# A change to a kernel

A Trainium2 kernel in Tile. Each change is traced through the code before it is run; then its result is given, and at the end why.

## The inputs

From the reference program:

~~~python
D_MODEL = 2048
BATCH = 1
SEQ = 256
DEPTH = 1
HEAD_DIM = 128
NSA_HEADS = 8
NSA_KV_HEADS = 2
CMP_LEN = 32
CMP_STRIDE = 16
CMP_HIDDEN = 2 * HEAD_DIM
SEL_BLOCK = 64
SEL_TOP_N = 16
NSA_WINDOW = 512
NSA_Q_CHUNK = 64
SWA_HEADS = 8
SWA_KV_HEADS = 2
SWA_WINDOW = 128
MOBA_HEADS = 8
MOBA_KV_HEADS = 2
MOBA_BLOCK = 256
MOBA_TOP_K = 3
MOBA_Q_CHUNK = 16
BAND_BLOCK = 128
N_BUCKETS = 32
BUCKET_MAX_DIST = 128
TOTAL_HEADS = NSA_HEADS + SWA_HEADS + MOBA_HEADS
N_BRANCHES = 3
MIX_WIDTH = NSA_HEADS * HEAD_DIM
D_FF = 4 * D_MODEL
RMS_EPS = 1e-6
NEG_INF = -1e30
FORCE_SCORE = 1e30
TINY = 1e-30
SPLIT_POINTS = tuple(int(v) for v in np.cumsum(SPLIT_SIZES)[:-1])
D_IN = sum(SPLIT_SIZES)
MEM_LEN = 256
EPS = 1e-6
POOL_WINDOWS = (2, 4, 8, 16)
POOL_GROUP_DIM = D_MODEL // 8
POOL_DIM = POOL_GROUP_DIM * len(POOL_WINDOWS)
HGRN_DK = 128
HGRN_DV = 128
HGRN_HEADS = D_MODEL // 256
HGRN_DIM = HGRN_HEADS * HGRN_DK
MIX_DIM = POOL_DIM + HGRN_DIM
IN_DIM = POOL_DIM + 4 * HGRN_DIM
def setup_inputs(seed=0):
    out = dict(first_inputs(seed))
    for name, value in second_inputs(seed + 1).items():
        if name != "x":
            out[name + "_2"] = value
    return out
def setup_inputs(seed=0):
    import zlib
    import numpy as np
    out = dict(_drawn_inputs(seed))
    spreads = {}
    factors = {'cmp_pos': 2.849,
     'swa_sinks': 8.0,
     'norm_mix': 7.232,
     'pool_scale_2': 3.863,
     'hgrn_norm_2': 8.0,
     'norm_xattn_2': 6.613,
     'norm_mem_2': 4.675,
     'norm_final_2': 7.973,
     'norm_mlp': 3.277,
     'norm_ffn_2': 8.0}
    for name, (base, spread) in spreads.items():
        noise = np.random.default_rng([zlib.crc32(name.encode()), seed]).standard_normal(out[name].shape)
        drawn = base * np.exp(spread * noise) if base else spread * noise
        out[name] = jnp.asarray(drawn.astype(out[name].dtype))
    for name, factor in factors.items():
        out[name] = (out[name] * factor).astype(out[name].dtype)
    return out
~~~

## The kernel

This version passes the check below. Parts that the changes do not touch are left out, as marked.

~~~python
import math
from contextlib import ExitStack
import numpy as np
import concourse.bass as bass
import concourse.tile as tile
from concourse import mybir
F32 = mybir.dt.float32
F32R = mybir.dt.float32r
I32 = mybir.dt.int32
U8 = mybir.dt.uint8
AF = mybir.ActivationFunctionType
ALU = mybir.AluOpType
AX = mybir.AxisListType
PSUM = bass.MemoryType.PSUM
DRAM = bass.MemoryType.DRAM
D = 2048
S = 256
P = 128
HD = 128
KK = 2
CB = 512
EPS = 1e-6
TINY = 1e-30
NEG = -1e30
N_LEVELS = 8
def _blocks(w, cols=None):
    w = np.asarray(w)
    k, n = w.shape
    w = w.reshape(k // (P * KK), KK, P, n // CB, CB)
    return np.ascontiguousarray(w.transpose(3, 0, 2, 1, 4))
def _col(v):
    v = np.asarray(v).reshape(-1)
    return np.ascontiguousarray(v.reshape(-1, P).T)
def _nat(x):
    return np.ascontiguousarray(np.asarray(x).reshape(2, P, -1).transpose(1, 0, 2))
def _trans(x):
    x = np.asarray(x).reshape(S, -1).T
    return np.ascontiguousarray(x.reshape(-1, P, S).transpose(1, 0, 2))
def _bucket(dist):
    n = np.maximum(dist, 0)
    ratio = np.log(np.maximum(n, 1).astype(np.float32) / np.float32(16)) / np.float32(math.log(8.0))
    large = np.minimum(16 + (ratio * np.float32(16)).astype(np.int32), 31)
    return np.where(n < 16, n, large)
# ... lines 44 to 78 left out
    band = np.zeros((4, S, S), f)
# ... lines 80 to 82 left out
        band[g] = ((d >= 0) & (d < w)).astype(f) / cnt[None, :] - (d == 0).astype(f)
# ... lines 84 to 88 left out
def _prepare(i):
# ... lines 90 to 105 left out
    w1 = g["cmp_w1"][0].reshape(2, 8, 4, P, 256)
# ... lines 107 to 126 left out
    a["router"] = np.ascontiguousarray(r.reshape(16, P, 20).transpose(1, 0, 2))
    a["w_gate"] = np.stack([_blocks(g["w_gate_2"][0, e])[0] for e in range(16)])
    a["w_up"] = np.stack([_blocks(g["w_up_2"][0, e])[0] for e in range(16)])
    a["w_down"] = np.stack([_blocks(g["w_down_2"][0, e]) for e in range(16)])
    a.update(_constants())
    return a
class Operand:
    def __init__(self, alloc, kt, name, n=S):
        self.per = 1024 // n
        self.hi = [alloc([self.per, n], F32R, name + "h") for _ in range(kt // self.per)]
        self.lo = [alloc([self.per, n], F32R, name + "l") for _ in range(kt // self.per)]
    def at(self, k, ts):
        g, j = divmod(k, self.per)
        return self.hi[g][:, j, ts], self.lo[g][:, j, ts]
    def group(self, k0, n, ts):
        g, j = divmod(k0, self.per)
        return self.hi[g][:, j:j + n, ts], self.lo[g][:, j:j + n, ts]
def tile_model(ctx, tc, A, out, dbg=None, upto=99):
    nc = tc.nc
    sb = ctx.enter_context(tc.tile_pool(name="sb", bufs=1))
    ps = ctx.enter_context(tc.tile_pool(name="ps", bufs=1, space=PSUM))
    dr = ctx.enter_context(tc.tile_pool(name="dr", bufs=1, space=DRAM))
    V, SC, G, T = nc.vector, nc.scalar, nc.gpsimd, nc.tensor
    N_RAW, N_HI, N_LO, N_S4, N_S2 = 6, 3, 3, 33, 9
    def s4(shape, dt=F32, name="s4"):
        return sb.tile([P] + shape, dt, tag="S4", bufs=N_S4, name=name)
    def s2(shape, dt=F32, name="s2"):
        assert int(np.prod(shape)) <= 512
        return sb.tile([P] + shape, dt, tag="S2", bufs=N_S2, name=name)
    def tiny(shape, dt=F32, name="tn", bufs=16):
        assert int(np.prod(shape)) <= 8
        return sb.tile([P] + shape, dt, tag="tiny", bufs=bufs, name=name)
    def keep(shape, name, dt=F32, p=P):
        return sb.tile([p] + shape, dt, tag="k_" + name, name=name)
    def const(name, eng=None, dt=F32):
        a = A[name]
        t = sb.tile(list(a.shape), dt, tag="k_" + name, name=name)
        (eng or nc.gpsimd).dma_start(t, a)
        return t
    def acc(name="acc"):
        return ps.tile([P, CB], F32, tag="acc", bufs=4, name=name)
    def misc(name="ms", dt=F32):
        return ps.tile([P, CB], dt, tag="ms", bufs=4, name=name)
    def bc(ap, n):
        return ap.unsqueeze(len(ap.shape)).to_broadcast(list(ap.shape) + [n])
    def row_all(name, off, n):
        a = A[name]
        return bass.AP(tensor=a.tensor, offset=a.offset + off, ap=[[0, P], [1, n]])
    def dump(name, ap):
        if dbg is not None and name in dbg:
            nc.sync.dma_start(dbg[name], ap)
    def wtile(src, shape, eng=None):
        raw = sb.tile([P] + shape, F32, tag="raw", bufs=N_RAW, name="raw")
        (eng or nc.sync).dma_start(raw, src)
        hi = sb.tile([P] + shape, F32R, tag="whi", bufs=N_HI, name="whi")
        SC.copy(hi, raw)
        lo = sb.tile([P] + shape, F32R, tag="wlo", bufs=N_LO, name="wlo")
        V.tensor_sub(lo, raw, hi.bitcast(F32))
        return hi, lo
    def mm3(o, x, wh, wl, first, last):
        xh, xl = x
        T.matmul(o, xh, wh, start=first, stop=False)
        T.matmul(o, xh, wl, start=False, stop=False)
        T.matmul(o, xl, wh, start=False, stop=last)
    TS = [slice(0, P), slice(P, 2 * P)]
    def dense_block(x, kt, src):
        p = [acc(), acc()]
        for kq in range(kt // KK):
            wh, wl = wtile(src[kq], [KK, CB])
            for k in range(KK):
                kk = kq * KK + k
                for t in range(2):
                    mm3(p[t], x.at(kk, TS[t]), wh[:, k], wl[:, k], kk == 0, kk == kt - 1)
        return p
    def split(dst, src, scale=None):
        h, l = dst
        if scale is None:
            SC.copy(h, src)
            V.tensor_sub(l, src, h.bitcast(F32))
        else:
            SC.mul(h, src, scale)
            V.scalar_tensor_tensor(l, src, scale, h.bitcast(F32), op0=ALU.mult, op1=ALU.subtract)
    def transposed(nat, n=4, mk=None):
        p = (mk or misc)("tp")
        for j in range(n):
            T.transpose(p[:, j * P:(j + 1) * P], nat[:, j * P:(j + 1) * P], ident)
        return p[:, :n * P].rearrange("p (j t) -> p j t", j=n)
    def operand(kt, name):
        return Operand(s4, kt, name)
    def norm_operand(dst, k0, t, nat, gain):
        p = transposed(nat)
        y = s2([4, P], name="gx")
        V.tensor_mul(y, p, bc(gain[:, k0:k0 + 4], P))
        split(dst.group(k0, 4, TS[t]), y)
    def sumsq(ss, t, j, src):
        sq = s2([CB], name="sq")
        SC.activation(sq, src, AF.Square, accum_out=ss[:, t, j:j + 1])
    def rstd_of(ss, n, name, m=2):
        v = keep([m], "rsv" + name)
        V.tensor_reduce(v, ss, op=ALU.add, axis=AX.X)
        return rstd_from(v, n, name, m)
    def rstd_from(v, n, name, m=2):
        r = keep([m], "rsr" + name)
        q = keep([m], "rsq" + name)
        V.tensor_scalar(v, v, 1.0 / n, EPS, op0=ALU.mult, op1=ALU.add)
        G.tensor_tensor(r, v, mhalf[:, 0:1].to_broadcast([P, m]), op=ALU.pow)
        V.tensor_mul(q, r, r)
        V.tensor_mul(q, q, v)
        V.tensor_scalar(q, q, -0.5, 1.5, op0=ALU.mult, op1=ALU.add)
        V.tensor_mul(r, r, q)
        return r
    def times(r, c, name):
        y = keep([r.shape[1]], name)
        V.tensor_scalar(y, r, c, None, op0=ALU.mult)
        return y
    gain1 = const("norm_mix", nc.sync)
    ident = const("c_ident")
# ... lines 244 to 246 left out
    for c in range(4):
        cs = slice(4 * c, 4 * c + 4)
        xt = s4([4, S], name="xt")
        nc.sync.dma_start(xt, A["x_tr"][:, cs])
        V.tensor_mul(xt, xt, bc(gain1[:, cs], S))
        split(h1.group(4 * c, 4, slice(0, S)), xt)
    def gated(tiles, after):
        for tl in tiles:
            flat = tl.rearrange("p a b -> p (a b)") if len(tl.shape) == 3 else tl
            V.tensor_copy(flat[:, 0:1], after)
    def load_nat(name, eng, after=None):
        ts = []
        for nb in range(4):
            x = s4([2, CB], name="xn")
            if after is not None:
                gated([x], after)
            eng.dma_start(x, A[name][:, :, nb * CB:(nb + 1) * CB])
            ts.append(x)
        return ts
    def stats(tiles, name):
        ss = keep([2, 4], "ss" + name)
        for nb in range(4):
            for t in range(2):
                sumsq(ss, t, nb, tiles[nb][:, t])
        return rstd_of(ss, D, name)
    r1 = stats(load_nat("x_nat", nc.gpsimd), "n1")
    rq = times(r1, HD ** -0.5, "rq")
    rh = times(r1, 0.5, "rh")
    relb = const("rel_bias")
    oneh, mrow, brow = [s2([CB], name="b%d" % j) for j in range(3)]
    nc.gpsimd.dma_start(oneh[:32], A["c_onehot"])
    nc.gpsimd.dma_start(mrow[:24], A["c_maskrow"])
    pb = misc("pb")
    T.matmul(pb[:24, :], relb, oneh[:32], start=True, stop=True)
    V.tensor_add(brow[:24], pb[:24, :], mrow[:24])
    bdr = dr.tile([24, CB], F32, name="bdr")
    nc.gpsimd.dma_start(bdr, brow[:24])
    def bias_tile(h0, nh=4, j0=0, n=S):
        b = s4([nh, n], name="bias")
        src = bass.AP(tensor=bdr.tensor, offset=bdr.offset + h0 * CB + 384 - j0 - n, ap=[[1, P], [CB, nh], [1, n]])
        nc.gpsimd.dma_start(b, src)
        return b
    def backward(b, h0, nh, c, n, step=1):
        base = b[:, h0, c:c + 1]
        return bass.AP(tensor=base.tensor, offset=base.offset,
                       ap=[list(base.ap[0]), [b.shape[2], nh], [-step, n]])
    def evac_nat(p, scale, mk=None):
        y = s2([CB], name="nat")
        SC.mul(y, p, scale)
        return y
    def block_T(p, dst, j0, scale):
        for t in range(2):
            tp = transposed(evac_nat(p[t], scale[:, t:t + 1]))
            V.tensor_copy(dst[:, j0:j0 + 4, TS[t]], tp)
    def evac_block(p, scale, name):
        y = s4([2, CB], name=name)
        for t in range(2):
            SC.mul(y[:, t], p[t], scale[:, t:t + 1])
        return y
    W = A["w_in"]
    akT = s4([4, S], name="akT")
    block_T(dense_block(h1, 16, W[0]), akT, 0, r1)
    def q_blocks(w, name):
        qs = []
        for j in range(2):
            q = s4([4, S], name=name)
            block_T(dense_block(h1, 16, w[j]), q, 0, rq)
            qs.append(q)
        return qs
    aqT = q_blocks(W[1:3], "aqT")
# ... lines 317 to 330 left out
    V.tensor_scalar(agate, agate, 0.5, 0.5, op0=ALU.mult, op1=ALU.add)
# ... lines 332 to 352 left out
        pc = acc("pc")
# ... lines 354 to 373 left out
        po = misc("po")
# ... lines 375 to 388 left out
    def probs(qT, h0, kT, bias, t, gate=None, sink=None):
        nh = 4 if t == 0 else 2
        nk = P * (t + 1)
        Ps = []
        for b in range(4 // nh):
            hl = b * nh
            hh = h0 + hl
            sp = misc("sp")
            sv = sp.rearrange("p (h k) -> p h k", h=nh)
            for j in range(nh):
                T.matmul(sv[:, j], qT[:, hl + j, TS[t]], kT[:, :nk], start=True, stop=True)
            L = s2([nh, nk], name="L")
            V.tensor_add(L, sv, backward(bias, hl, nh, nk - 1, nk))
            nm = tiny([nh], name="nm")
            V.tensor_reduce(nm, L, op=ALU.max, axis=AX.X, negate=True)
            if sink is not None:
                V.tensor_tensor(nm, nm, sink[0][:, hh:hh + nh], op=ALU.min)
            sm = tiny([nh], name="sm")
            for j in range(nh):
                SC.activation(L[:, j], L[:, j], AF.Exp, bias=nm[:, j:j + 1], accum_out=sm[:, j:j + 1])
            if sink is not None:
                e = tiny([nh], name="es")
                V.tensor_add(e, sink[1][:, hh:hh + nh], nm)
                SC.activation(e, e, AF.Exp)
                V.tensor_add(sm, sm, e)
            V.tensor_scalar(sm, sm, TINY, None, op0=ALU.max)
            V.reciprocal(sm, sm)
            if gate is not None:
                V.tensor_mul(sm, sm, gate[:, hh:hh + nh])
            V.tensor_mul(L, L, bc(sm, nk))
            Ps.append(L)
        pt = s4([t + 1, CB], name="PT")
        for kb in range(t + 1):
            tp = misc("tp")
            for j in range(4):
                T.transpose(tp[:, j * P:(j + 1) * P], Ps[j // nh][:, j % nh, kb * P:(kb + 1) * P], ident)
            SC.copy(pt[:, kb], tp)
        return pt
    def pv(o, pt, v, t, first, last):
        for kb in range(t + 1):
            T.matmul(o, v[:, kb], pt[:, kb], start=first and kb == 0, stop=last and kb == t)
    def as4(p):
        return p.rearrange("p (j t) -> p j t", j=4)
    biases = [bias_tile(0), bias_tile(4)]
# ... lines 433 to 435 left out
    for t in range(2):
# ... lines 437 to 440 left out
        L = s2([8, 16], name="Lc")
# ... lines 442 to 444 left out
        for kv in range(2):
# ... lines 446 to 450 left out
        V.tensor_reduce(nm, Lv, op=ALU.max, axis=AX.X)
# ... lines 452 to 455 left out
        V.tensor_reduce(sm, Lv, op=ALU.add, axis=AX.X)
        V.tensor_scalar(sm, sm, TINY, None, op0=ALU.max)
# ... lines 458 to 460 left out
        tp = misc("tpc")
        T.transpose(tp[:, :P], L.rearrange("p a b -> p (a b)"), ident)
        V.tensor_copy(ptc[:, t], tp[:, :P])
    for kv in range(2):
        h0 = 4 * kv
        for t in range(2):
            psel = probs(aqT[kv], h0, akT[:, kv], biases[kv], t, gate=agate[:, t, 1:24:3])
            pwin = probs(aqT[kv], h0, akT[:, 2 + kv], biases[kv], t, gate=agate[:, t, 2:24:3])
            o = misc("o")
            pv(o, psel, av[:, :, kv * P:(kv + 1) * P], t, True, False)
            pv(o, pwin, av[:, :, 256 + kv * P:256 + (kv + 1) * P], t, False, False)
            for j in range(4):
                T.matmul(o[:, j * P:(j + 1) * P], Vz[:, h0 + j], ptc[:, t], start=False, stop=j == 3)
            split(bra.group(h0, 4, TS[t]), as4(o))
    if dbg and "bra" in dbg:
        dump_op(nc, dbg["bra"], bra)
    if upto <= 1:
        return
    snk = keep([8], "snk")
    nc.gpsimd.dma_start(snk, row_all("sinks", 0, 8))
    nsnk = keep([8], "nsnk")
    V.tensor_scalar(nsnk, snk, -1.0, None, op0=ALU.mult)
    def plain_branch(w, h_off, name, sink=None):
        p = dense_block(h1, 16, w[0])
        kT = s4([2, S], name=name + "kT")
        v = s4([2, S], name=name + "v")
        for t in range(2):
            y = s2([S], name="nat")
            SC.mul(y, p[t][:, :S], r1[:, t:t + 1])
            SC.mul(v[:, t], p[t][:, S:], r1[:, t:t + 1])
            V.tensor_copy(kT[:, :, TS[t]], transposed(y, 2))
        qT = q_blocks(w[1:3], name + "q")
        op = operand(8, name)
        for kv in range(2):
            bias = bias_tile(h_off + 4 * kv)
            for t in range(2):
                pp = probs(qT[kv], 4 * kv, kT[:, kv], bias, t, sink=sink)
                o = misc("o")
                pv(o, pp, v[:, :, kv * P:(kv + 1) * P], t, True, True)
                split(op.group(4 * kv, 4, TS[t]), as4(o))
        return op
    brb = plain_branch(W[5:8], 8, "brb", sink=(nsnk, snk))
    brc = plain_branch(W[8:11], 16, "brc")
    for n, op in (("brb", brb), ("brc", brc)):
        if dbg and n in dbg:
            dump_op(nc, dbg[n], op)
    if upto <= 2:
        return
    mixed = [s4([2, CB], name="mixed") for _ in range(4)]
    mixT = None
    for m, op in enumerate((bra, brb, brc)):
        if m == 2:
            mixT = operand(16, "mixT")
        for nb in range(4):
            pg = dense_block(h1, 16, W[11 + 4 * m + nb])
            gate = []
            for t in range(2):
                g = s2([CB], name="mg")
                SC.activation(g, pg[t], AF.Tanh, scale=rh[:, t:t + 1])
                gate.append(g)
            py = dense_block(op, 8, A["w_branch"][m, nb])
            for t in range(2):
                if m == 0:
                    V.scalar_tensor_tensor(mixed[nb][:, t], gate[t], 1.0, py[t], op0=ALU.add, op1=ALU.mult)
                else:
                    V.scalar_tensor_tensor(gate[t], gate[t], 1.0, py[t], op0=ALU.add, op1=ALU.mult)
                    V.tensor_add(mixed[nb][:, t], mixed[nb][:, t], gate[t])
# ... lines 528 to 536 left out
    def residual_block(nb, p, ss, h, gain):
        for t in range(2):
            V.tensor_add(x[nb][:, t], x[nb][:, t], p[t])
            finish_block(nb, t, ss, h, gain)
    def finish_block(nb, t, ss, h, gain):
        sumsq(ss, t, nb, x[nb][:, t])
        norm_operand(h, 4 * nb, t, x[nb][:, t], gain)
    def dump_x(name):
        if dbg and name in dbg:
            for nb in range(4):
                nc.sync.dma_start(dbg[name][:, :, nb * CB:(nb + 1) * CB], x[nb])
    ss2 = keep([2, 4], "ss2")
    for nb in range(4):
# ... lines 550 to 554 left out
    def mlp_in(c):
        hid = operand(16, "hid")
        for nb in range(4):
            p = dense_block(h2, 16, A["w_mlp_in"][4 * c + nb])
            for t in range(2):
                y = s2([CB], name="hn")
                SC.activation(y, p[t], AF.Relu, scale=r2[:, t:t + 1])
                V.tensor_mul(y, y, y)
                split(hid.group(4 * nb, 4, TS[t]), transposed(y))
        return hid
    gain3 = const("norm_mix_2")
    h3 = None
    ssa, ssb = keep([2, 4], "ssa"), keep([2, 4], "ssb")
    hids = [mlp_in(0)]
    for c in range(4):
        if c < 3:
            hids.append(mlp_in(c + 1))
        if c == 3:
            h3 = operand(16, "h3")
        for nb in range(4):
            if c == 3:
                gf = s2([CB], name="gf")
                nc.gpsimd.dma_start(gf, row_all("norm_final_row", nb * CB, CB))
            p = dense_block(hids[c], 16, A["w_mlp_out"][c, nb])
            for t in range(2):
                xt = x[nb][:, t]
                V.tensor_add(xt, xt, p[t])
                if c == 3:
                    sumsq(ssa, t, nb, xt)
                    V.tensor_mul(xt, xt, gf)
                    sumsq(ssb, t, nb, xt)
                    norm_operand(h3, 4 * nb, t, xt, gain3)
    ra = rstd_of(ssa, D, "na")
    vb = keep([2], "vb")
    V.tensor_reduce(vb, ssb, op=ALU.add, axis=AX.X)
    V.tensor_mul(vb, vb, ra)
    V.tensor_mul(vb, vb, ra)
    rab = rstd_from(vb, D, "nb")
    V.tensor_mul(rab, rab, ra)
    dump_x("x2")
    if upto <= 5:
        return
    W = A["w_in_2"]
    rab_h = times(rab, 0.5, "rab_h")
    one = keep([1], "one")
    V.memset(one, 1.0)
    lev = s4([8, P], F32R, name="lev")
    lev8 = s2([4, P], F32R, name="lev8")
    for dst, k0 in ((lev, 0), (lev8, 8)):
        n = dst.shape[1]
        raw = s4([n, P], name="levraw")
        gated([raw], rab[:, 0:1])
        nc.gpsimd.dma_start(raw, A["c_levels"][:, k0:k0 + n])
        SC.copy(dst, raw)
    lmask = keep([N_LEVELS, P], "lmask", U8)
    lmf = s4([N_LEVELS, P], name="lmf")
    gated([lmf], rab[:, 0:1])
    nc.gpsimd.dma_start(lmf, A["c_levelmask"])
    V.tensor_copy(lmask, lmf)
    hgn = keep([P], "hgn")
    nc.gpsimd.dma_start(hgn, row_all("hgrn_norm_2", 0, P))
    mixT2 = operand(16, "mixT2")
    def hgrn_half(hb):
        l0, d, lm = [s2([CB], name="lb%d" % j) for j in range(3)]
        nc.gpsimd.dma_start(l0, row_all("hgrn_lb", hb * CB, CB))
        nc.gpsimd.dma_start(d, row_all("hgrn_lb", 1024 + hb * CB, CB))
        V.tensor_sub(d, d, l0)
        V.scalar_tensor_tensor(l0, d, -1.0, d, op0=ALU.mult, op1=ALU.max)
        SC.activation(l0, l0, AF.Exp, scale=-1.0)
        SC.activation(l0, l0, AF.Ln, bias=one)
        V.scalar_tensor_tensor(l0, d, 0.0, l0, op0=ALU.max, op1=ALU.add)
        V.tensor_sub(lm, d, l0)
        def b2(ap):
            return ap.unsqueeze(1).to_broadcast([P, 2, CB])
        f = evac_block(dense_block(h3, 16, W[2 + hb]), rab, "f")
        a = s4([2, CB], name="a")
        b = s4([2, CB], name="b")
        V.scalar_tensor_tensor(a, f, -1.0, f, op0=ALU.mult, op1=ALU.max)
        SC.activation(a, a, AF.Exp, scale=-1.0)
        SC.activation(a, a, AF.Ln, bias=one)
        V.scalar_tensor_tensor(a, f, 0.0, a, op0=ALU.min, op1=ALU.subtract)
        V.tensor_sub(f, a, f)
        V.tensor_add(f, f, b2(lm))
        SC.activation(f, f, AF.Exp)
        V.tensor_add(a, a, b2(d))
        V.scalar_tensor_tensor(b, a, -1.0, a, op0=ALU.mult, op1=ALU.max)
        SC.activation(b, b, AF.Exp, scale=-1.0)
        SC.activation(b, b, AF.Ln, bias=one)
        V.scalar_tensor_tensor(a, a, 0.0, b, op0=ALU.max, op1=ALU.add)
        V.tensor_sub(a, a, b2(l0))
        lf = (s4([2, CB], F32R, name="lfh"), s4([2, CB], F32R, name="lfl"))
        split(lf, a)
        def silu2(p, name):
            y = s4([2, CB], name=name)
            for t in range(2):
                th = s2([CB], name="th")
                SC.activation(th, p[t], AF.Tanh, scale=rab_h[:, t:t + 1])
                SC.mul(y[:, t], p[t], rab[:, t:t + 1])
                V.scalar_tensor_tensor(y[:, t], th, 1.0, y[:, t], op0=ALU.add, op1=ALU.mult)
            return y
        q = silu2(dense_block(h3, 16, W[hb]), "q")
        qT = s4([4, S], name="qT")
# ... lines 657 to 665 left out
        for h in range(4):
# ... lines 667 to 670 left out
            for t in range(2):
                E = s4([8, P], name="E")
# ... lines 673 to 686 left out
                for half in range(2):
                    sp = misc("hs")
                    for j in range(4):
                        l = 4 * half + j
                        lhs, rhs = (kt, qt) if l == 0 else (E[:, l], E[:, l])
                        T.matmul(sp[:, j * P:(j + 1) * P], lhs, rhs, start=True, stop=True)
                    for j in range(4):
                        V.copy_predicated(sc[:, t], lmask[:, 4 * half + j], sp[:, j * P:(j + 1) * P])
            sp = misc("ho")
            T.matmul(sp[:, :P], E0[0][:, 0], E0[1][:, 0], start=True, stop=True)
            V.tensor_copy(sc[:, 2], sp[:, :P])
            po = misc("o")
            T.matmul(po[:, 0:P], sc[:, 0], v[:, 0, hd], start=True, stop=True)
            T.matmul(po[:, P:2 * P], sc[:, 1], v[:, 1, hd], start=True, stop=False)
            T.matmul(po[:, P:2 * P], sc[:, 2], v[:, 0, hd], start=False, stop=True)
            for t in range(2):
                V.tensor_copy(o2[t][:, h], po[:, t * P:(t + 1) * P])
        for t in range(2):
            sq = s2([4, P], name="sq")
# ... lines 706 to 708 left out
            r = rstd_from(vs, P, "h%d%d" % (hb, t), 4)
            V.tensor_mul(o2[t], o2[t], as4(g[:, t]))
            V.tensor_mul(o2[t], o2[t], bc(r, P))
            split(mixT2.group(8 + 4 * hb, 4, TS[t]), transposed(o2[t].rearrange("p a b -> p (a b)")), 0.5)
    for hb in range(2):
        hgrn_half(hb)
    u = [evac_block(dense_block(h3, 16, W[8 + j]), rab, "u") for j in range(2)]
    pws = keep([8], "pws")
    nc.gpsimd.dma_start(pws, A["pool_scale_2"])
    for g in range(4):
        band = s2([2, S], name="band")
        nc.gpsimd.dma_start(band, A["c_band"][:, :, g])
        pw = s2([2, S], name="pw")
        nc.gpsimd.dma_start(pw, A["pool_w"][:, g])
        pp = misc("pp")
        for c in range(2):
            cc = 2 * (g % 2) + c
            for s in range(2):
                T.matmul(pp[:, c * S:(c + 1) * S], u[g // 2][:, s, cc * P:(cc + 1) * P], band[:, s],
                         start=s == 0, stop=s == 1)
        pT = s2([2, S], name="pT")
        V.tensor_copy(pT.rearrange("p a b -> p (a b)"), pp)
        po = misc("po")
        for dd in range(2):
            for c in range(2):
                T.matmul(po[:, dd * S:(dd + 1) * S], pw[:, c, dd * P:(dd + 1) * P], pT[:, c], start=c == 0, stop=c == 1)
        for dd in range(2):
            k = 2 * g + dd
            h, l = mixT2.at(k, slice(0, S))
            split((h, l), po[:, dd * S:(dd + 1) * S], pws[:, k:k + 1])
    if dbg and "mixT2" in dbg:
        dump_op(nc, dbg["mixT2"], mixT2)
    if upto <= 6:
        return
# ... lines 743 to 745 left out
    for nb in range(4):
        p = dense_block(mixT2, 16, A["w_out_2"][nb])
        for t in range(2):
            V.scalar_tensor_tensor(x[nb][:, t], x[nb][:, t], ra[:, t:t + 1], p[t], op0=ALU.mult, op1=ALU.add)
            finish_block(nb, t, ss5, h5, gain5)
    r5 = rstd_of(ss5, D, "n5")
# ... lines 752 to 768 left out
    oT = operand(16, "oT")
    for j in range(4):
        kT = s4([4, S], name="xkT")
        block_T(dense_block(memh, 16, A["xwk"][j]), kT, 0, rm)
        v = evac_block(dense_block(memh, 16, A["xwv"][j]), rm, "xv")
        qT = s4([4, S], name="xqT")
        block_T(dense_block(h5, 16, A["xwq"][j]), qT, 0, r5q)
        sp = misc("xs")
        for t in range(2):
            for k in range(4):
                T.matmul(sp[:, t * S:(t + 1) * S], qT[:, k, TS[t]], kT[:, k], start=k == 0, stop=k == 3)
        sv = sp.rearrange("p (t m) -> p t m", t=2)
        nm, sm = tiny([2], name="nm"), tiny([2], name="sm")
        V.tensor_reduce(nm, sv, op=ALU.max, axis=AX.X, negate=True)
        L = s2([2, S], name="xL")
        for t in range(2):
            SC.activation(L[:, t], sv[:, t], AF.Exp, bias=nm[:, t:t + 1], accum_out=sm[:, t:t + 1])
        V.reciprocal(sm, sm)
        V.tensor_mul(L, L, bc(sm, S))
        tp = misc("tp")
        for mb in range(2):
            for t in range(2):
                T.transpose(tp[:, mb * S + t * P:mb * S + (t + 1) * P], L[:, t, mb * P:(mb + 1) * P], ident)
        pT = s2([2, S], name="xPT")
        V.tensor_copy(pT.rearrange("p a b -> p (a b)"), tp)
        for b in range(2):
            po = misc("xo")
            for dd in range(2):
                d0 = (2 * b + dd) * P
                for mb in range(2):
                    T.matmul(po[:, dd * S:(dd + 1) * S], v[:, mb, d0:d0 + P], pT[:, mb], start=mb == 0, stop=mb == 1)
            split(oT.group(4 * j + 2 * b, 2, slice(0, S)), po.rearrange("p (a b) -> p a b", a=2))
    gain6 = const("norm_ffn_col")
    wr = s2([16, 20], name="wr")
    gated([wr], r5[:, 0:1])
    nc.gpsimd.dma_start(wr, A["router"])
    ss6 = keep([2, 4], "ss6")
    prt = [misc("prt%d" % t) for t in range(2)]
    for nb in range(4):
        p = dense_block(oT, 16, A["xwo"][nb])
        for t in range(2):
            xt = x[nb][:, t]
            V.tensor_add(xt, xt, p[t])
            sumsq(ss6, t, nb, xt)
            y = s2([4, P], name="gx")
            V.tensor_mul(y, transposed(xt), bc(gain6[:, 4 * nb:4 * nb + 4], P))
            for j in range(4):
                k = 4 * nb + j
                T.matmul(prt[t][:, :20], y[:, j], wr[:, k], start=k == 0, stop=k == 15)
    r6 = rstd_of(ss6, D, "n6")
    dump_x("x4")
    if upto <= 8:
        return
    hn = []
    for nb in range(4):
        gr = s2([CB], name="gr")
        nc.gpsimd.dma_start(gr, row_all("norm_ffn_2_row", nb * CB, CB))
        y = s4([2, CB], name="hn")
        hi = s4([2, CB], F32R, name="hnh")
        for t in range(2):
            V.scalar_tensor_tensor(y[:, t], x[nb][:, t], r6[:, t:t + 1], gr, op0=ALU.mult, op1=ALU.mult)
        lo = s4([2, CB], F32R, name="hnl")
        if dbg and "h" in dbg:
            nc.sync.dma_start(dbg["h"][:, :, nb * CB:(nb + 1) * CB], y)
        split((hi, lo), y)
        hn.append((hi, lo))
    def small(shape, name):
        return keep(shape, "rt_" + name)
    down4 = const("c_down4")
    before = const("c_before")
    iota = const("c_iota")
    ones = keep([P], "ones")
    V.memset(ones, 1.0)
    dn = down4.unsqueeze(1).to_broadcast([P, 2, 4])
    def first_max(z, name):
        m = small([2], name + "m")
        V.tensor_reduce(m, z, op=ALU.max, axis=AX.X)
        o = small([2, 4], name + "o")
        V.tensor_tensor(o, z, bc(m, 4), op=ALU.is_equal)
        V.tensor_mul(o, o, dn)
        f = small([2], name + "f")
        V.tensor_reduce(f, o, op=ALU.max, axis=AX.X)
        V.tensor_tensor(o, o, bc(f, 4), op=ALU.is_equal)
        return m, o
    lg = small([2, 20], "lg")
    for t in range(2):
        V.tensor_scalar(lg[:, t], prt[t][:, :20], r6[:, t:t + 1], None, op0=ALU.mult)
    gm4, gs4 = small([2], "gm"), small([2], "gs")
    pg = small([2, 4], "pg")
    V.tensor_reduce(gm4, lg[:, :, 0:4], op=ALU.max, axis=AX.X)
    V.tensor_sub(pg, lg[:, :, 0:4], bc(gm4, 4))
    SC.activation(pg, pg, AF.Exp)
    V.tensor_reduce(gs4, pg, op=ALU.add, axis=AX.X)
    V.reciprocal(gs4, gs4)
    V.tensor_mul(pg, pg, bc(gs4, 4))
    ptop, oh = first_max(pg, "g")
    le = small([2, 4, 4], "le")
    V.tensor_mul(le, lg[:, :, 4:20].rearrange("p t (g e) -> p t g e", g=4), bc(oh, 4))
    sel = small([2, 4], "sel")
    V.tensor_reduce(sel, le.rearrange("p t g e -> p t e g"), op=ALU.add, axis=AX.X)
    v1, oh1 = first_max(sel, "a")
    V.scalar_tensor_tensor(sel, oh1, NEG, sel, op0=ALU.mult, op1=ALU.add)
    v2, oh2 = first_max(sel, "b")
    e2, w1 = small([2], "e2"), small([2], "w1")
    V.tensor_sub(e2, v2, v1)
    SC.activation(e2, e2, AF.Exp)
    V.tensor_scalar(w1, e2, 1.0, None, op0=ALU.add)
    V.reciprocal(w1, w1)
    V.tensor_mul(w1, w1, ptop)
    V.tensor_scalar(w1, w1, 0.5, None, op0=ALU.mult)
    V.tensor_mul(e2, e2, w1)
    comb = small([2, 4], "comb")
    V.tensor_mul(oh1, oh1, bc(w1, 4))
    V.tensor_mul(oh2, oh2, bc(e2, 4))
    V.tensor_add(comb, oh1, oh2)
    pr = misc("pr")
    T.matmul(pr[:, 0:4], before, oh[:, 0], start=True, stop=True)
    T.matmul(pr[:, 4:8], before, oh[:, 1], start=True, stop=False)
    T.matmul(pr[:, 4:8], ones, oh[:, 0], start=False, stop=True)
    T.matmul(pr[:, 8:12], ones, oh[:, 0], start=True, stop=False)
    T.matmul(pr[:, 8:12], ones, oh[:, 1], start=False, stop=True)
    rk4, rank = small([2, 4], "rk4"), small([2], "rank")
    V.tensor_mul(rk4, pr[:, 0:8].rearrange("p (t g) -> p t g", t=2), oh)
    V.tensor_reduce(rank, rk4, op=ALU.add, axis=AX.X)
    def group_round(slot0, member, weights):
        Pm = s2([2, P], F32R, name="Pm")
        for t in range(2):
            V.tensor_scalar(Pm[:, t], iota[:, slot0:slot0 + P], rank[:, t:t + 1], member[:, t],
                            op0=ALU.is_equal, op1=ALU.mult)
        tp = acc("tp")
        for t in range(2):
            T.transpose(tp[:, TS[t]], Pm[:, t].bitcast(F32), ident)
        PT = s2([2, P], F32R, name="PmT")
        V.tensor_copy(PT.rearrange("p a b -> p (a b)"), tp[:, :S])
        pc = acc("pc")
        for t in range(2):
            T.matmul(pc[:, :4], Pm[:, t].bitcast(F32), comb[:, t], start=t == 0, stop=t == 1)
        cs = tiny([4], name="cs")
        V.tensor_copy(cs, pc[:, :4])
        hg = Operand(s4, 16, "hg", P)
        for b in range(4):
            for part in range(2):
                pg = acc("pg")
                for j in range(4):
                    for t in range(2):
                        T.matmul(pg[:, j * P:(j + 1) * P], hn[b][part][:, t, j * P:(j + 1) * P], Pm[:, t],
                                 start=t == 0, stop=t == 1)
                dst = hg.group(4 * b, 4, slice(0, P))[part]
                if part == 0:
                    SC.copy(dst, as4(pg))
                else:
                    V.tensor_copy(dst, as4(pg))
        ya = [misc("ya") for _ in range(4)]
        ALLP = slice(0, P)
        for e in range(4):
            wg, wu, wd, eng = weights(e)
            pp = []
            for w in (wg, wu):
                p = acc("gu")
                for kq in range(8):
                    wh, wl = wtile(w[kq], [KK, CB], eng)
                    for k in range(KK):
                        kk = kq * KK + k
                        mm3(p, hg.at(kk, ALLP), wh[:, k], wl[:, k], kk == 0, kk == 15)
                pp.append(p)
            sg, hid = s2([CB], name="sg"), s2([CB], name="hid")
            SC.activation(sg, pp[0], AF.Tanh, scale=0.5)
            V.scalar_tensor_tensor(hid, sg, 1.0, pp[0], op0=ALU.add, op1=ALU.mult)
            V.scalar_tensor_tensor(hid, hid, cs[:, e:e + 1], pp[1], op0=ALU.mult, op1=ALU.mult)
            hh, hl = s2([4, P], F32R, name="hh"), s2([4, P], F32R, name="hl")
            split((hh, hl), transposed(hid, 4, acc))
            for nb in range(4):
                for kq in range(2):
                    wh, wl = wtile(wd[nb, kq], [KK, CB], eng)
                    for k in range(KK):
                        kk = kq * KK + k
                        mm3(ya[nb], (hh[:, kk], hl[:, kk]), wh[:, k], wl[:, k],
                            e == 0 and kk == 0, e == 3 and kk == 3)
        for nb in range(4):
            yh, yl = s2([CB], F32R, name="yh"), s2([CB], F32R, name="yl")
            split((yh, yl), ya[nb])
            for t in range(2):
                po = acc("un")
                T.matmul(po, PT[:, t], yh, start=True, stop=False)
                T.matmul(po, PT[:, t], yl, start=False, stop=True)
                V.tensor_add(x[nb][:, t], x[nb][:, t], po)
    for g in range(4):
        group_round(0, oh[:, :, g:g + 1],
                    lambda e: (A["w_gate"][4 * g + e], A["w_up"][4 * g + e], A["w_down"][4 * g + e], nc.sync))
    over, osum = small([4], "over"), small([2], "osum")
    V.tensor_scalar(over, pr[:, 8:12], 128.0, None, op0=ALU.is_gt)
    V.tensor_reduce(osum[:, 0:1], over, op=ALU.add, axis=AX.X)
    gi = small([4], "gi")
    V.tensor_scalar(gi, down4, -1.0, 4.0, op0=ALU.mult, op1=ALU.add)
    V.tensor_mul(gi, gi, over)
    V.tensor_reduce(osum[:, 1:2], gi, op=ALU.add, axis=AX.X)
    oint = keep([2], "rt_oint", I32)
    V.tensor_copy(oint, osum)
    mem4, member = small([2, 4], "mem4"), small([2, 1], "member")
    V.tensor_mul(mem4, oh, over.unsqueeze(1).to_broadcast([P, 2, 4]))
    V.tensor_reduce(member[:, :, 0], mem4, op=ALU.add, axis=AX.X)
    any_over = nc.values_load(oint[0:1, 0:1], min_val=0, max_val=1)
    which = nc.values_load(oint[0:1, 1:2], engines=(mybir.EngineType.Activation,), min_val=0, max_val=3)
    with tc.If(any_over > 0):
        def dyn(name, e):
            w = A[name][bass.ds(which * 4 + e, 1)]
            return w.rearrange("a b c p k n -> (a b) c p k n") if len(w.shape) == 6 else w.rearrange(
                "a b p k n -> (a b) p k n")
        group_round(P, member, lambda e: (dyn("w_gate", e), dyn("w_up", e), dyn("w_down", e), nc.scalar))
    dump_x("x5")
    ss7 = keep([2, 4], "ss7")
    for nb in range(4):
        for t in range(2):
            sumsq(ss7, t, nb, x[nb][:, t])
    r7 = rstd_of(ss7, D, "n7")
    for nb in range(4):
        gr = s2([CB], name="gr")
        gated([gr], ss6[:, 0, 0:1])
        nc.gpsimd.dma_start(gr, row_all("norm_final_2_row", nb * CB, CB))
        for t in range(2):
            xt = x[nb][:, t]
            V.scalar_tensor_tensor(xt, xt, r7[:, t:t + 1], gr, op0=ALU.mult, op1=ALU.mult)
            nc.sync.dma_start(out[TS[t], nb * CB:(nb + 1) * CB], xt)
def dump_op(nc, dst, op):
    n = len(op.hi)
    for g in range(n):
        nc.sync.dma_start(dst[0, :, g * op.per:(g + 1) * op.per], op.hi[g].bitcast(F32))
        nc.sync.dma_start(dst[1, :, g * op.per:(g + 1) * op.per], op.lo[g].bitcast(F32))
def _launch(inputs, build):
    import concourse.bacc as _bacc
    import concourse.tile as _tile
    from concourse.bass_utils import run_bass_kernel_spmd as _run
    arrays = {f"in_{k}": v for k, v in _prepare(inputs).items()}
    nc = _bacc.Bacc("TRN2", target_bir_lowering=False, num_devices=1)
    A = {k[3:]: nc.dram_tensor(k, v.shape, mybir.dt.from_np(v.dtype), kind="ExternalInput").ap()
         for k, v in arrays.items()}
    out = nc.dram_tensor("out", (S, D), F32, kind="ExternalOutput").ap()
# ... lines 1006 to 1009 left out
def kernel(**inputs):
    return _launch(inputs, tile_model)
~~~

## The check

Each version is built for the chip and then run in the instruction-level simulator with its race detector on. The run must end, and the outputs must be finite and agree with the reference within bounds. A version can fail by a data race, a semaphore race, a deadlock, NaN or inf, wrong values, a read of memory that it has not written, or a refusal by the build. The simulator fills memory that was never written with NaN and refuses most reads of bytes that still belong to an earlier tile. Tile gives a tile its slot at its first write; tiles of one tag take their slots in the order in which the code first writes them, while other ready work may be reordered; a deadlock over slots is found when the kernel is built. The race detector takes semaphore waits and drains, with what follows from them, as order. Queue order serves between TensorE's matmuls and transposes, except in the row-tile case below; on another engine it does not order a compute instruction's write after an earlier compute instruction's read, whatever the distance. It also counts as data races, when nothing orders them, two engines on one PSUM bank and 32-partition quadrant, reads included; two matmuls from different row tiles of one tiling mode into one bank and quadrant; and two Pool instructions in which different Q7 cores both read or both write the same 16 partitions, the cores being counted from each operand's start partition. A wait on an engine's compute instruction covers its earlier compute instructions. Most reads of SBUF or PSUM bytes last written under another tensor's name are refused, padding included.

## Change 1, to the kernel above

~~~diff
--- before.py
+++ after.py
@@ -147,12 +147,16 @@
     ps = ctx.enter_context(tc.tile_pool(name="ps", bufs=1, space=PSUM))
     dr = ctx.enter_context(tc.tile_pool(name="dr", bufs=1, space=DRAM))
     V, SC, G, T = nc.vector, nc.scalar, nc.gpsimd, nc.tensor
-    N_RAW, N_HI, N_LO, N_S4, N_S2 = 6, 3, 3, 33, 9
+    N_RAW, N_HI, N_LO, N_S4, N_S2 = 6, 4, 4, 29, 10
+    N_GATHER = 4
     def s4(shape, dt=F32, name="s4"):
         return sb.tile([P] + shape, dt, tag="S4", bufs=N_S4, name=name)
     def s2(shape, dt=F32, name="s2"):
         assert int(np.prod(shape)) <= 512
         return sb.tile([P] + shape, dt, tag="S2", bufs=N_S2, name=name)
+    def s1(shape, dt=F32, name="s1"):
+        assert int(np.prod(shape)) <= 256
+        return sb.tile([P] + shape, dt, tag="S1", bufs=4, name=name)
     def tiny(shape, dt=F32, name="tn", bufs=16):
         assert int(np.prod(shape)) <= 8
         return sb.tile([P] + shape, dt, tag="tiny", bufs=bufs, name=name)
@@ -281,8 +285,10 @@
     V.tensor_add(brow[:24], pb[:24, :], mrow[:24])
     bdr = dr.tile([24, CB], F32, name="bdr")
     nc.gpsimd.dma_start(bdr, brow[:24])
-    def bias_tile(h0, nh=4, j0=0, n=S):
+    def bias_tile(h0, nh=4, j0=0, n=S, after=None):
         b = s4([nh, n], name="bias")
+        if after is not None:
+            gated([b], after)
         src = bass.AP(tensor=bdr.tensor, offset=bdr.offset + h0 * CB + 384 - j0 - n, ap=[[1, P], [CB, nh], [1, n]])
         nc.gpsimd.dma_start(b, src)
         return b
@@ -492,7 +498,7 @@
         qT = q_blocks(w[1:3], name + "q")
         op = operand(8, name)
         for kv in range(2):
-            bias = bias_tile(h_off + 4 * kv)
+            bias = bias_tile(h_off + 4 * kv, after=qT[kv][:, 0, 0:1])
             for t in range(2):
                 pp = probs(qT[kv], 4 * kv, kT[:, kv], bias, t, sink=sink)
                 o = misc("o")
@@ -574,6 +580,7 @@
         for nb in range(4):
             if c == 3:
                 gf = s2([CB], name="gf")
+                gated([gf], hids[3].hi[nb].bitcast(F32)[:, 0, 0:1])
                 nc.gpsimd.dma_start(gf, row_all("norm_final_row", nb * CB, CB))
             p = dense_block(hids[c], 16, A["w_mlp_out"][c, nb])
             for t in range(2):
@@ -616,6 +623,7 @@
     mixT2 = operand(16, "mixT2")
     def hgrn_half(hb):
         l0, d, lm = [s2([CB], name="lb%d" % j) for j in range(3)]
+        gated([l0, d], rab[:, 0:1])
         nc.gpsimd.dma_start(l0, row_all("hgrn_lb", hb * CB, CB))
         nc.gpsimd.dma_start(d, row_all("hgrn_lb", 1024 + hb * CB, CB))
         V.tensor_sub(d, d, l0)
@@ -717,8 +725,9 @@
     nc.gpsimd.dma_start(pws, A["pool_scale_2"])
     for g in range(4):
         band = s2([2, S], name="band")
+        pw = s2([2, S], name="pw")
+        gated([band, pw], u[g // 2][:, 0, 0:1])
         nc.gpsimd.dma_start(band, A["c_band"][:, :, g])
-        pw = s2([2, S], name="pw")
         nc.gpsimd.dma_start(pw, A["pool_w"][:, g])
         pp = misc("pp")
         for c in range(2):
@@ -800,18 +809,26 @@
             split(oT.group(4 * j + 2 * b, 2, slice(0, S)), po.rearrange("p (a b) -> p a b", a=2))
     gain6 = const("norm_ffn_col")
     wr = s2([16, 20], name="wr")
-    gated([wr], r5[:, 0:1])
+    gated([wr], oT.hi[0].bitcast(F32)[:, 0, 0:1])
     nc.gpsimd.dma_start(wr, A["router"])
     ss6 = keep([2, 4], "ss6")
+    hn = []
     prt = [misc("prt%d" % t) for t in range(2)]
     for nb in range(4):
         p = dense_block(oT, 16, A["xwo"][nb])
+        gr = s2([CB], name="gr")
+        gated([gr], oT.hi[nb].bitcast(F32)[:, 0, 0:1])
+        nc.gpsimd.dma_start(gr, row_all("norm_ffn_2_row", nb * CB, CB))
+        hn.append((s4([2, CB], F32R, name="hnh"), s4([2, CB], F32R, name="hnl")))
         for t in range(2):
             xt = x[nb][:, t]
             V.tensor_add(xt, xt, p[t])
             sumsq(ss6, t, nb, xt)
             y = s2([4, P], name="gx")
             V.tensor_mul(y, transposed(xt), bc(gain6[:, 4 * nb:4 * nb + 4], P))
+            yn = s2([CB], name="gn")
+            V.tensor_mul(yn, xt, gr)
+            split((hn[nb][0][:, t], hn[nb][1][:, t]), yn)
             for j in range(4):
                 k = 4 * nb + j
                 T.matmul(prt[t][:, :20], y[:, j], wr[:, k], start=k == 0, stop=k == 15)
@@ -819,19 +836,6 @@
     dump_x("x4")
     if upto <= 8:
         return
-    hn = []
-    for nb in range(4):
-        gr = s2([CB], name="gr")
-        nc.gpsimd.dma_start(gr, row_all("norm_ffn_2_row", nb * CB, CB))
-        y = s4([2, CB], name="hn")
-        hi = s4([2, CB], F32R, name="hnh")
-        for t in range(2):
-            V.scalar_tensor_tensor(y[:, t], x[nb][:, t], r6[:, t:t + 1], gr, op0=ALU.mult, op1=ALU.mult)
-        lo = s4([2, CB], F32R, name="hnl")
-        if dbg and "h" in dbg:
-            nc.sync.dma_start(dbg["h"][:, :, nb * CB:(nb + 1) * CB], y)
-        split((hi, lo), y)
-        hn.append((hi, lo))
     def small(shape, name):
         return keep(shape, "rt_" + name)
     down4 = const("c_down4")
@@ -875,12 +879,15 @@
     V.tensor_scalar(w1, e2, 1.0, None, op0=ALU.add)
     V.reciprocal(w1, w1)
     V.tensor_mul(w1, w1, ptop)
-    V.tensor_scalar(w1, w1, 0.5, None, op0=ALU.mult)
+    r6h, r62 = times(r6, 0.5, "r6h"), small([2], "r62")
+    V.tensor_mul(r62, r6, r6h)
+    V.tensor_mul(w1, w1, r62)
     V.tensor_mul(e2, e2, w1)
-    comb = small([2, 4], "comb")
+    comb = small([2, 5], "comb")
     V.tensor_mul(oh1, oh1, bc(w1, 4))
     V.tensor_mul(oh2, oh2, bc(e2, 4))
-    V.tensor_add(comb, oh1, oh2)
+    V.tensor_add(comb[:, :, 0:4], oh1, oh2)
+    V.tensor_copy(comb[:, :, 4], r6h)
     pr = misc("pr")
     T.matmul(pr[:, 0:4], before, oh[:, 0], start=True, stop=True)
     T.matmul(pr[:, 4:8], before, oh[:, 1], start=True, stop=False)
@@ -890,36 +897,48 @@
     rk4, rank = small([2, 4], "rk4"), small([2], "rank")
     V.tensor_mul(rk4, pr[:, 0:8].rearrange("p (t g) -> p t g", t=2), oh)
     V.tensor_reduce(rank, rk4, op=ALU.add, axis=AX.X)
-    def group_round(slot0, member, weights):
-        Pm = s2([2, P], F32R, name="Pm")
-        for t in range(2):
-            V.tensor_scalar(Pm[:, t], iota[:, slot0:slot0 + P], rank[:, t:t + 1], member[:, t],
-                            op0=ALU.is_equal, op1=ALU.mult)
-        tp = acc("tp")
-        for t in range(2):
-            T.transpose(tp[:, TS[t]], Pm[:, t].bitcast(F32), ident)
-        PT = s2([2, P], F32R, name="PmT")
-        V.tensor_copy(PT.rearrange("p a b -> p (a b)"), tp[:, :S])
-        pc = acc("pc")
-        for t in range(2):
-            T.matmul(pc[:, :4], Pm[:, t].bitcast(F32), comb[:, t], start=t == 0, stop=t == 1)
-        cs = tiny([4], name="cs")
-        V.tensor_copy(cs, pc[:, :4])
-        hg = Operand(s4, 16, "hg", P)
-        for b in range(4):
-            for part in range(2):
+    def gather(slot0, members):
+        n = len(members)
+        N = n * P
+        sel = [(s2 if n <= 4 else s4)([n, P], F32R, name="Pm") for _ in range(2)]
+        for t in range(2):
+            for m, member in enumerate(members):
+                V.tensor_scalar(sel[t][:, m], iota[:, slot0:slot0 + P], rank[:, t:t + 1], member[:, t],
+                                op0=ALU.is_equal, op1=ALU.mult)
+        per = 1024 // N
+        hi = [s4([per, N], F32R, name="hgh") for _ in range(16 // per)]
+        lo = [s4([per, N], F32R, name="hgl") for _ in range(16 // per)]
+        kb = CB // N
+        for k0 in range(0, 16, kb):
+            for part, op in ((0, hi), (1, lo)):
                 pg = acc("pg")
-                for j in range(4):
+                for j in range(kb):
+                    b, c = divmod(k0 + j, 4)
                     for t in range(2):
-                        T.matmul(pg[:, j * P:(j + 1) * P], hn[b][part][:, t, j * P:(j + 1) * P], Pm[:, t],
-                                 start=t == 0, stop=t == 1)
-                dst = hg.group(4 * b, 4, slice(0, P))[part]
+                        T.matmul(pg[:, j * N:(j + 1) * N], hn[b][part][:, t, c * P:(c + 1) * P],
+                                 sel[t].rearrange("p a b -> p (a b)"), start=t == 0, stop=t == 1)
+                dst = op[k0 // per][:, k0 % per:k0 % per + kb].rearrange("p a b -> p (a b)")
                 if part == 0:
-                    SC.copy(dst, as4(pg))
+                    SC.copy(dst, pg)
                 else:
-                    V.tensor_copy(dst, as4(pg))
+                    V.tensor_copy(dst, pg)
+        got = []
+        for m in range(n):
+            tp = acc("tp")
+            for t in range(2):
+                T.transpose(tp[:, TS[t]], sel[t][:, m].bitcast(F32), ident)
+            back = s1([2, P], F32R, name="back")
+            V.tensor_copy(back.rearrange("p a b -> p (a b)"), tp[:, :S])
+            pc = acc("pc")
+            for t in range(2):
+                T.matmul(pc[:, :5], sel[t][:, m].bitcast(F32), comb[:, t], start=t == 0, stop=t == 1)
+            cs = tiny([5], name="cs")
+            V.tensor_copy(cs, pc[:, :5])
+            ms = slice(m * P, (m + 1) * P)
+            got.append((lambda k, ms=ms: (hi[k // per][:, k % per, ms], lo[k // per][:, k % per, ms]), cs, back))
+        return got
+    def experts(hg, cs, back, weights, last=False):
         ya = [misc("ya") for _ in range(4)]
-        ALLP = slice(0, P)
         for e in range(4):
             wg, wu, wd, eng = weights(e)
             pp = []
@@ -929,10 +948,10 @@
                     wh, wl = wtile(w[kq], [KK, CB], eng)
                     for k in range(KK):
                         kk = kq * KK + k
-                        mm3(p, hg.at(kk, ALLP), wh[:, k], wl[:, k], kk == 0, kk == 15)
+                        mm3(p, hg(kk), wh[:, k], wl[:, k], kk == 0, kk == 15)
                 pp.append(p)
             sg, hid = s2([CB], name="sg"), s2([CB], name="hid")
-            SC.activation(sg, pp[0], AF.Tanh, scale=0.5)
+            SC.activation(sg, pp[0], AF.Tanh, scale=cs[:, 4:5])
             V.scalar_tensor_tensor(hid, sg, 1.0, pp[0], op0=ALU.add, op1=ALU.mult)
             V.scalar_tensor_tensor(hid, hid, cs[:, e:e + 1], pp[1], op0=ALU.mult, op1=ALU.mult)
             hh, hl = s2([4, P], F32R, name="hh"), s2([4, P], F32R, name="hl")
@@ -949,12 +968,16 @@
             split((yh, yl), ya[nb])
             for t in range(2):
                 po = acc("un")
-                T.matmul(po, PT[:, t], yh, start=True, stop=False)
-                T.matmul(po, PT[:, t], yl, start=False, stop=True)
+                T.matmul(po, back[:, t], yh, start=True, stop=False)
+                T.matmul(po, back[:, t], yl, start=False, stop=True)
                 V.tensor_add(x[nb][:, t], x[nb][:, t], po)
-    for g in range(4):
-        group_round(0, oh[:, :, g:g + 1],
-                    lambda e: (A["w_gate"][4 * g + e], A["w_up"][4 * g + e], A["w_down"][4 * g + e], nc.sync))
+    def static(g):
+        return lambda e: (A["w_gate"][4 * g + e], A["w_up"][4 * g + e], A["w_down"][4 * g + e], nc.sync)
+    for g0 in range(0, 4, N_GATHER):
+        got = gather(0, [oh[:, :, g:g + 1] for g in range(g0, g0 + N_GATHER)])
+        for g in range(g0, g0 + N_GATHER):
+            experts(*got[g - g0], static(g))
+    late = got[-1][1][:, 0:1]
     over, osum = small([4], "over"), small([2], "osum")
     V.tensor_scalar(over, pr[:, 8:12], 128.0, None, op0=ALU.is_gt)
     V.tensor_reduce(osum[:, 0:1], over, op=ALU.add, axis=AX.X)
@@ -974,7 +997,8 @@
             w = A[name][bass.ds(which * 4 + e, 1)]
             return w.rearrange("a b c p k n -> (a b) c p k n") if len(w.shape) == 6 else w.rearrange(
                 "a b p k n -> (a b) p k n")
-        group_round(P, member, lambda e: (dyn("w_gate", e), dyn("w_up", e), dyn("w_down", e), nc.scalar))
+        got = gather(P, [member])
+        experts(*got[0], lambda e: (dyn("w_gate", e), dyn("w_up", e), dyn("w_down", e), nc.scalar))
     dump_x("x5")
     ss7 = keep([2, 4], "ss7")
     for nb in range(4):
@@ -983,7 +1007,7 @@
     r7 = rstd_of(ss7, D, "n7")
     for nb in range(4):
         gr = s2([CB], name="gr")
-        gated([gr], ss6[:, 0, 0:1])
+        gated([gr], late)
         nc.gpsimd.dma_start(gr, row_all("norm_final_2_row", nb * CB, CB))
         for t in range(2):
             xt = x[nb][:, t]
~~~

### Trace

1. Hunks in order.
- Slot counts: `whi`/`wlo` 3→4, S4 33→29, S2 9→10, new tag S1 (4 slots of 256 elements).
- `bias_tile` gains `after`; `plain_branch` gates `bias` on `qT[kv]`.
- `gf`, `l0`/`d`, `band`/`pw` and `wr` get a gating write or a new gate source.
- `hn` (8 S4 tiles) is built inside the `xwo` loop from `xt*gr`, without `r6`; the old `hn` loop goes.
- `w1` is scaled by `r62`; `comb` grows to [2,5], with `r6h` in column 4.
- `group_round` splits into `gather` (acc, S2, S4, S1, tiny) and `experts`; the Tanh scale becomes `cs[:, 4:5]`.
- All four groups are gathered at once; the final `gr` is gated on `late`.

2. SBUF per partition. Before: raw 24 + whi 12 + wlo 12 + S4 132 + S2 18 = 198 KiB. After: 24 + 16 + 16 + 116 + 20 + S1 4 = 196 KiB. The new keep tiles hold a few elements each, so the total falls.

3. Do 29 S4 slots suffice? `operand(16)` has `per`=4, so 8 tiles; `operand(8)` has 4. The allocation of `x` is left out; it is counted as four S4 tiles, the larger case.
- `brc` branch: h1 8, bra 4, brb 4, kT, v, qT 2, op 4, bias 2, pt 1 = 27 at most.
- Mix, m=2: h1 8, brc 4, mixed 4, mixT 8 = 24, or 28 with x.
- MLP, c=0: x 4, h2 8, hids[0] 8, hids[1] 8 = 28. At c=1, `mlp_in(2)` follows the last reads of hids[0] in c=0. c=2 repeats 28. At c=3 h2 is dead: x, hids[3], h3 = 20.
- Cross-attention: j=2 holds x 4, h5 8, memh 8, oT 4, kT, v, qT = 27. j=3 holds 26 plus kT = 27; `v` is written after memh's last reads.
- `xwo` loop: x 4, oT 8, hn 8 = 20.
- `gather`, n=4: N=512, `per`=2, hi 8, lo 8, hn 8, x 4 = 28. `sel` is in S2, and oT's last readers are in the `xwo` loop.
- Inside the `If`: `per`=8, so 2+2, hn 8, x 4 = 16.
The highest printed count is 28, one below the limit. Parts of the first attention branch, `hgrn_half` and the memory load are left out and are not counted.

4. Gating writes. `gated` runs `V.tensor_copy(flat[:, 0:1], after)`, then the DMA overwrites the whole tile; Tile tracks that write-after-write and adds the wait. Is each source written before it is read?
- `qT[kv][:, 0, 0:1]`: by `block_T` in `q_blocks`, above the loop.
- `hids[3].hi[nb]`: by `mlp_in(3)`, called at c=2.
- `rab`, and `u[g // 2]` from `evac_block`: above their uses.
- `oT.hi[nb]`: group `4*j+2*b` lands in tile j at offset 0 for b=0, so [:, 0, 0:1] is written at j=nb.
No source depends on the tile that it gates, so no cycle forms. All operands are SBUF on VectorE; the F32R sources are bitcast to F32.

5. New `hn`. For nb=0, t=0: `V.tensor_add(xt, xt, p[t])`, `V.tensor_mul(yn, xt, gr)`, then `split` writes `hn[0][0][:, 0]` on ScalarE and `hn[0][1][:, 0]` on VectorE. t=1 fills the other half, and nb=3 completes all eight tiles before `gather` reads them. S2 holds wr, gr, sq, y, yn: 5 of 10. The removed loop carried no explicit waits; its read of `x` before the experts' updates now sits in this loop and is tracked on the same tiles.

6. Algebra. With hn = x·gr, the gate and up products are g/r6 and u/r6. `tanh(cs[4]·g/r6)` with cs[4] = 0.5·r6 is tanh(0.5·g), the old value. hid = (1+sg)·(g/r6)·cs[e]·(u/r6), and `r62 = r6·r6h` = 0.5·r6² replaces the old 0.5, so r6² cancels. `e2` is multiplied by the scaled `w1`, so the second expert carries the same factor. An empty slot has a zero `sel` column: cs = 0, products 0, tanh(0) = 0, all finite. The router still uses `y` and `r6` unchanged.

7. `comb`. Columns 0:4 come from `tensor_add`, column 4 from `tensor_copy(comb[:, :, 4], r6h)`, [P,2] into a view of step 5. `comb[:, 1]` starts at byte 20, a multiple of the 4-byte element as the Trainium skill page "SBUF — State Buffer" requires. All five columns are written before `T.matmul(pc[:, :5], ...)`, and `cs` copies exactly those five. On a fp32 matmul with five moving columns the Trainium skill does not say anything beyond the 512-column ceiling; this stays a small open risk at the build.

8. `gather` indices, n=4, `kb`=1. k0=0: b,c=0,0, output `pg[:, 0:512]`, dst `op[0][:, 0:1]`. k0=7: b,c=1,3, dst `op[3][:, 1:2]`. k0=15: b,c=3,3, dst `op[7][:, 1:2]`. Feature block k is 4b+c, matching `hi[k // 2][:, k % 2, ms]` in the reader. The output of 512 fp32 is one bank. One group is open per `pg`: t=0 starts, t=1 accumulates.
For n=1, `kb`=4: k0=4 gives b=1, c=0..3, dst `op[0][:, 4:8]`; k0=12 gives `op[1][:, 4:8]`, contiguous 512 elements. Four groups share the bank. The Trainium skill page "PSUM — Partial Sum Buffer" states that a start flag clears bits and not data, and that matmuls complete in program order; each j closes before the next starts, so finished columns survive.

9. Small tags. `back` takes 4 of 4 S1 slots, each released by the last `un` matmul of its group; the fifth, inside the `If`, comes after all four `experts` calls. `ms=ms` binds the slice per member. `tiny` holds four `cs` plus one, of 16. acc tiles in `gather` are each read once and released; `experts` holds `pp[0]`, `pp[1]` and a transpose, 3 of 4.

10. `ya` needs all four misc slots while `pr` has a reader, `over`, printed after the experts. `over` reads only `pr` and writes a keep tile, so it is ready once the `pr` matmuls end; Tile may move ready work forward, which frees the slot. `prt` is released by `lg`. The four slots become available.

11. `late = got[-1][1][:, 0:1]` is evaluated before `got` is rebound in the `If`. It names group 3's `cs`, written by `V.tensor_copy(cs, pc[:, :5])` outside the conditional block. The later `gated([gr], late)` is a tracked reader, so the slot is not handed to the `cs` inside the `If`; the bytes exist on either branch.

12. Weighing. No printed line leads to a fault: the scaling cancels, indices agree, every new read has a writer, and all synchronisation is Tile's. The main residual risk is a slot deadlock at 29 S4 slots in the uncounted sections, then a refusal of the five-column matmul. The riskiest new access is the read of `late` after the `If`, closed by `late = got[-1][1][:, 0:1]` standing before the rebinding. The forecast is a pass.

Verdict before the run: it passes the check (chance of passing: 77 in 100).

### Result

The version passed the check.

## Why change 1 passed

A near version read memory that it had not written, or went out of bounds:

~~~text
RuntimeError: Attempt to read data for sbuf tensor cs_23452 (id: 4305) accessed memory that's potentially conflicting with
  - nm_3008 (line 162, 
~~~

From that version to this one:

~~~diff
--- before.py
+++ after.py
@@ -978,4 +978,5 @@
         for g in range(g0, g0 + N_GATHER):
             experts(*got[g - g0], static(g))
+    late = got[-1][1][:, 0:1]
     over, osum = small([4], "over"), small([2], "osum")
     V.tensor_scalar(over, pr[:, 8:12], 128.0, None, op0=ALU.is_gt)
@@ -1007,5 +1008,5 @@
     for nb in range(4):
         gr = s2([CB], name="gr")
-        gated([gr], got[0][1][:, 0:1])
+        gated([gr], late)
         nc.gpsimd.dma_start(gr, row_all("norm_final_2_row", nb * CB, CB))
         for t in range(2):
~~~

The most fragile place is the gate source of the final `gr` tiles. The name `got` is rebound inside `with tc.If(any_over > 0):` by `got = gather(P, [member])`. In the near version `gated([gr], got[0][1][:, 0:1])` stands after that block, so it names the `cs` whose one writer, `V.tensor_copy(cs, pc[:, :5])`, is inside the conditional block. If no group counts more than 128 tokens the block is skipped, which is likely the case here; no run shows the branch taken. That `cs` is then never written, and its `tiny` slot keeps an earlier tile's bytes. The message fits: a read of `cs_23452` conflicts with `nm_3008`, and `nm` comes from the same `tiny` tag. The message does not name the reading instruction; the gate copy is the only read that differs between the two versions.

The rule comes from the check: most reads of bytes last written under another tensor's name are refused. `late = got[-1][1][:, 0:1]` is evaluated before the rebinding, so it names the `cs` of group 3, written outside the block on either branch. On a chip (not run) the near version's stale value would land in `gr[:, 0:1]` and be overwritten by the DMA that follows.

The trace in hindsight. The forecast was right. Step 11 decided it, and step 12 named the read of `late` as the riskiest access, the same line that the near version broke. The pass settles, for the build and the simulator, the open doubts: 29 S4 slots in the uncounted sections (step 3), the five-column fp32 matmul (step 7) and the release of `pr` before `ya` takes four misc slots (step 10). Step 3 rested on left-out lines for `x`, `memh`, `h2` and `h5`, and counted `x` as four S4 tiles by assumption. Step 10 rested on the scheduler moving `over` forward. Step 8's n=1 indices lie inside the `If`, likely not run.

To carry over. When a Python name is rebound inside a `tc.If` block, check every use of that name after the block: the tile it names must have a writer that runs on the branch not taken as well.
